# A change to a kernel

A Trainium2 kernel in Tile. Each change is traced through the code before it is run; then its result is given, and at the end why.

## The inputs

From the reference program:

~~~python
D_MODEL = 1024
BATCH = 1
SEQ = 512
DEPTH = 2
N_A_LAYERS = (DEPTH + 1) // 2
N_B_LAYERS = DEPTH - N_A_LAYERS
GDN_HEADS = 8
GDN_HEAD_DIM = 128
GDN_WIDTH = GDN_HEADS * GDN_HEAD_DIM
GDN_CONV = 4
GDN_CHUNK = 64
NSA_HEADS = 16
NSA_GROUPS = 4
NSA_HPG = NSA_HEADS // NSA_GROUPS
NSA_HEAD_DIM = 64
NSA_WIDTH = NSA_HEADS * NSA_HEAD_DIM
CMP_BLOCK = 32
CMP_STRIDE = 16
CMP_HIDDEN = 2 * NSA_HEAD_DIM
SEL_BLOCK = 64
TOP_N = 16
WINDOW = 512
Q_BLOCK = 128
N_BRANCHES = 3
N_KV_PARTS = 2 * N_BRANCHES
REL_BUCKETS = 32
REL_MAX_DIST = 128
MOE_GROUPS = 4
MOE_EXPERTS_PER_GROUP = 4
MOE_EXPERTS = MOE_GROUPS * MOE_EXPERTS_PER_GROUP
MOE_TOP_K = 2
MOE_HIDDEN = 256
DEEPNORM_ALPHA = (2 * DEPTH) ** 0.25
DEEPNORM_BETA = (8 * DEPTH) ** -0.25
LN_EPS = 1e-5
NORM_EPS = 1e-6
NEG_INF = -1e30
kernel_name = 'hybrid_gdn_nsa_hmoe_deepnorm'
~~~

The reference program's inputs, by name, type and shape:

~~~text
x: float32 [1, 512, 1024]
gdn_w_in: float32 [1, 1024, 4112]
gdn_conv_w: float32 [1, 4, 3072]
gdn_a_log: float32 [1, 8]
gdn_dt_bias: float32 [1, 8]
gdn_norm_w: float32 [1, 128]
gdn_w_o: float32 [1, 1024, 1024]
nsa_w_kv: float32 [1024, 1536]
cmp_k_pos: float32 [32, 64]
cmp_k_w1: float32 [2048, 128]
cmp_k_w2: float32 [128, 64]
cmp_v_pos: float32 [32, 64]
cmp_v_w1: float32 [2048, 128]
cmp_v_w2: float32 [128, 64]
nsa_w_in: float32 [1, 1024, 1072]
nsa_w_o: float32 [1, 1024, 1024]
rel_bias: float32 [32, 16]
ln_mix_g: float32 [2, 1024]
ln_mix_b: float32 [2, 1024]
ln_ffn_g: float32 [2, 1024]
ln_ffn_b: float32 [2, 1024]
moe_w_grp: float32 [2, 1024, 4]
moe_b_grp: float32 [2, 4]
moe_w_rt: float32 [2, 1024, 16]
moe_b_rt: float32 [2, 16]
moe_w_gate: float32 [2, 16, 1024, 256]
moe_w_up: float32 [2, 16, 1024, 256]
moe_w_down: float32 [2, 16, 256, 1024]
~~~

## The kernel

This version passes the check below. Parts that the changes do not touch are left out, as marked.

~~~python
import math
from contextlib import ExitStack
import numpy as _np
import concourse.bacc as _bacc
import concourse.bass as bass
import concourse.tile as _tile
from concourse import mybir
from concourse.bass_utils import run_bass_kernel_spmd as _run
F32 = mybir.dt.float32
F32R = mybir.dt.float32r
F16 = mybir.dt.float16
I32 = mybir.dt.int32
AF = mybir.ActivationFunctionType
OP = mybir.AluOpType
AX = mybir.AxisListType
PSUM = bass.MemoryType.PSUM
DRAM = bass.MemoryType.DRAM
T, D, P = 512, 1024, 128
NT, KC = T // P, D // P
GH = 8
NH, NG, HD = 16, 4, 64
E, EG, EH = 16, 4, 256
CAP = T
HOT = 128
ALPHA = 4.0 ** 0.25
NEG = -1e30
SK = 640
NRAW, NRAW2 = 3, 7
def _consts():
    c = {}
    i = _np.arange(P)
    c["ident"] = _np.eye(P)
    c["triu"] = i[:, None] <= i[None, :]
    c["ones"] = _np.ones((P, P))
    s, t = i[:, None], i[None, :]
    c["m1"] = (s // 64 == t // 64) & (s % 64 < 32) & (t % 64 >= 32)
    c["m2"] = (s < 64) & (t >= 64)
    c["striu"] = s < t
    c["iota"] = _np.broadcast_to(t, (P, P))
    z = _np.zeros((P, P))
    z[:, :EG] = EG - _np.arange(EG)
    z[:, EG:EG + E] = HOT * _np.arange(E)
    z[:, EG + E:EG + E + NT] = i[:, None] + P * _np.arange(NT)
    z[:, 32] = i >= 31
    c["misc"] = z
    return c
def _onehot():
    d = _np.arange(-512, 512)
    n = _np.maximum(d, 0)
    nf = _np.maximum(n, 1).astype(_np.float32)
    large = 16 + (_np.log(nf / _np.float32(16)) / _np.float32(math.log(8.0)) * _np.float32(16)).astype(_np.int32)
    b = _np.where(n < 16, n, _np.minimum(large, 31))
    oh = _np.zeros((33, 1024), _np.float32)
    oh[_np.where(d < 0, 32, b), _np.arange(1024)] = 1.0
    return _np.ascontiguousarray(_np.concatenate([oh, oh[:, ::-1]], 1))
_OH = _onehot()
_C = _consts()
_CN = list(_C)
_CST = _np.ascontiguousarray(_np.concatenate([_np.asarray(_C[k], _np.float32) for k in _CN], 1))
class K:
    def __init__(self, ctx, tc, A, out, dbg=None):
        self.ctx, self.tc, self.nc, self.A, self.out, self.dbg = ctx, tc, tc.nc, A, out, dbg or {}
        self.n = 0
        self.cp = ctx.enter_context(self.pool("cp"))
        self.dr = ctx.enter_context(tc.tile_pool(name="dr", bufs=1, space=DRAM))
# ... lines 66 to 68 left out
        self.cst = self.cp.tile([P, len(_CN) * P], F32, name="cst")
        nc.sync.dma_start(self.cst, A["cst"])
        self.c = {k: self.cst[:, i * P:(i + 1) * P] for i, k in enumerate(_CN)}
        self.ident = self.c["ident"]
        m = self.c["misc"]
        self.c["rowok"] = m[:, 32:33]
        self.c["rev"], self.c["ebase"], self.c["tval"] = m[:, :EG], m[:, EG:EG + E], m[:, EG + E:EG + E + NT]
        self.mh = self.cp.tile([P, 4], F32, name="mh")
        nc.gpsimd.memset(self.mh, -0.5)
        self.one = self.cp.tile([P, 1], F32, name="one")
        nc.gpsimd.memset(self.one, 1.0)
    def pool(self, name, side="left"):
        return self.tc.tile_pool(name=name, bufs=1, side=side, reuse_waits="tile")
    def psum(self, name):
        return self.tc.tile_pool(name=name, bufs=1, space=PSUM, reuse_waits="tile")
    def t(self, pool, shape, tag, dt=F32, bufs=None):
        self.n += 1
        return pool.tile(list(shape), dt, name=f"{tag}_{self.n}", tag=tag, **({} if bufs is None else {"bufs": bufs}))
    def bank(self, tag="mm", bufs=2, dt=F32):
        return self.t(self.ps, [P, 512], tag, dt, bufs)
    def raw(self, src, shape):
        i = self.nraw
        self.nraw += 1
        if self.ring == 2 or self.ring == 3 and i % (NRAW + NRAW2) >= NRAW:
            w = self.t(self.wp2, [P, 2048], "raw2", bufs=NRAW2)
        else:
            w = self.t(self.wp, [P, 2048], "raw", bufs=NRAW)
        v = w[:, :shape[0] * shape[1]].rearrange("p (a b) -> p a b", b=shape[1])
        if isinstance(src, list):
            n = P // len(src)
            for i, a in enumerate(src):
                self.nc.sync.dma_start(v[i * n:(i + 1) * n], a)
        else:
            self.nc.sync.dma_start(v, src)
        return v
    def split(self, dst, src, hi="act", lo="pool"):
        nc = self.nc
        h, l = dst
        if hi == "act":
            nc.scalar.copy(h, src)
        elif hi == "dve":
            nc.vector.tensor_copy(h, src)
        if lo == "both":
            n = src.shape[1] // 2
            nc.vector.tensor_tensor(l[:, :n], src[:, :n], h[:, :n], op=OP.subtract)
            nc.gpsimd.tensor_tensor(l[:, n:], src[:, n:], h[:, n:], op=OP.subtract)
            return
        e = nc.vector if lo == "dve" else nc.gpsimd
        e.tensor_tensor(l, src, h, op=OP.subtract)
    def spl(self, pool, src, n, bufs, lo="pool"):
        a, b = src.shape[1:]
        h = self.t(pool, [P, n], "wh", F32R, bufs)[:, :a * b].rearrange("p (a b) -> p a b", b=b)
        l = self.t(pool, [P, n], "wl", F32R, bufs)[:, :a * b].rearrange("p (a b) -> p a b", b=b)
        self.split((h, l), src, "act", lo)
        return h, l
    def mm3(self, ps, a, b, start, stop):
        nc = self.nc
        nc.tensor.matmul(ps, a[0], b[0], start=start, stop=False)
        nc.tensor.matmul(ps, a[0], b[1], start=False, stop=False)
        nc.tensor.matmul(ps, a[1], b[0], start=False, stop=stop)
    def dump(self, name, ap):
        if name in self.dbg:
            self.nc.sync.dma_start(self.dbg[name], ap)
    def load_xT(self, pool):
        nc, A = self.nc, self.A
        x = self.chunks(pool)
        xs = []
        for tt in range(NT // 2):
            r = self.t(self.wp, [P, 2048], "raw", bufs=NRAW).rearrange("p (a b) -> p a b", b=D)
            nc.sync.dma_start(r, A["x"][0, tt * 2 * P:(tt + 1) * 2 * P, :].rearrange("(a p) b -> p a b", p=P))
            xs += [r[:, a, :].rearrange("p (a k) -> p k a", k=KC) for a in range(2)]
        for k in range(KC):
            ps = self.bank(("mm", "kq", "sm", "o")[k % 4])
            for tt in range(NT):
                nc.tensor.transpose(ps[:, tt * P:(tt + 1) * P], xs[tt][:, k, :], self.ident)
            self.split((x[0][k], x[1][k]), ps, "act", "dve")
        return x
    def chunks(self, pool):
        return tuple([self.t(pool, [P, T], n, F32R, KC) for _ in range(KC)] for n in ("xh", "xl"))
    def proj(self, ps, w, x, c0, m):
        for k in range(KC):
            a = (w[0][:, k, c0:c0 + m], w[1][:, k, c0:c0 + m])
            self.mm3(ps, a, (x[0][k], x[1][k]), k == 0, k == KC - 1)
    def proj_raw(self, pool, ps, raw, x):
        for i in range(2):
            w = self.spl(pool, raw[:, 4 * i:4 * i + 4, :], 4 * P, 3, "dve")
            for k in range(4):
                a = (w[0][:, k, :], w[1][:, k, :])
                kk = 4 * i + k
                self.mm3(ps, a, (x[0][kk], x[1][kk]), kk == 0, kk == KC - 1)
    def gdn(self, xp):
        nc, A, tc = self.nc, self.A, self.tc
        g_left = ExitStack()
        gp = g_left.enter_context(self.pool("gp"))
        t = lambda shape, tag, dt=F32, bufs=1: self.t(gp, shape, tag, dt, bufs)
        w_in = A["gdn_w_in"][0].rearrange("(p k) c -> p k c", k=KC)
        cw = t([P, 4, 24], "cw")
        cwr = t([96, P], "cwr")
        nc.sync.dma_start(cwr, A["gdn_conv_w"][0].rearrange("j (c p) -> (j c) p", p=P))
        ps = self.bank("sm", 2)
# ... lines 169 to 181 left out
        x = self.load_xT(xp)
        wab = self.spl(gp, self.raw(w_in[:, :, 4 * D:4 * D + 16], (KC, 16)), 4 * P, 3, "dve")
        ps = self.bank()
        self.proj(ps[:16, :], wab, x, 0, 16)
# ... lines 186 to 195 left out
        ps = self.bank("sm", 2)
# ... lines 197 to 204 left out
        col = lambda tag: t([P, NT, GH], tag)
        gc, ngc, gl, beta, hbeta, nbegc, kd0, egl = (col(n) for n in
                                                    ("gc", "ngc", "gl", "beta", "hbeta", "nbegc", "kd0", "egl"))
        f = lambda a: a.rearrange("p a b -> p (a b)")
        nc.vector.tensor_copy(f(gc), psc[:, 0:32])
        nc.vector.tensor_scalar(f(ngc), psc[:, 0:32], -1.0, None, op0=OP.mult)
        nc.vector.tensor_copy(f(gl), psc[:, 32:64])
        nc.vector.tensor_tensor(f(kd0), f(gl), f(gc), op=OP.subtract)
        nc.scalar.activation(f(kd0), f(kd0), AF.Exp)
        nc.scalar.activation(f(egl), f(gl), AF.Exp)
        nc.scalar.activation(f(nbegc), f(gc), AF.Exp)
        nc.scalar.activation(beta, gb[:, :, 8:16], AF.Exp)
# ... lines 217 to 226 left out
        S = {}
        grp = lambda part, g: self.raw(w_in[:, :, part * D + g * 2 * P: part * D + (g + 1) * 2 * P], (KC, 2 * P))
        pend = []
        def step(n=1):
            for _ in range(n):
                pend[:] = [a for a in pend if next(a, True) is None]
        def heads(part, g0, g1, after):
            for g in range(g0, g1):
                wcol = grp(part, g)
                for hh in range(2):
                    h = 2 * g + hh
                    ps = self.bank()
                    self.proj_raw(gp, ps, wcol[:, :, hh * P:(hh + 1) * P], x)
                    a = after(h, ps)
                    next(a)
                    step()
                    pend.append(a)
        def conv(part, h, ps, dst):
            ci = part * GH + h
            y = dst if dst is not None else t([P, T], "y2", bufs=2)
            nc.scalar.mul(y, ps, cw[:, 3, ci:ci + 1])
            for j in (1, 2, 3):
                nc.vector.scalar_tensor_tensor(y[:, j:], ps[:, :T - j], cw[:, 3 - j, ci:ci + 1], y[:, j:],
                                               op0=OP.mult, op1=OP.add)
            th = t([P, T], "th", bufs=1)
            nc.scalar.activation(th, y, AF.Tanh, scale=0.5)
            nc.vector.scalar_tensor_tensor(y, th, 1.0, y, op0=OP.add, op1=OP.mult)
            return y
        def on_k(h, ps):
            S[h, "k"] = conv(1, h, ps, t([P, T], "k", bufs=GH))
            yield
            yield from self.gdn_k(t, S, h, S[h, "k"], beta, nbegc, kd0, ngc, d_gc, d_br)
        def on_q(h, ps):
            q = conv(0, h, ps, t([P, T], "q", bufs=GH))
            yield
            self.gdn_q(t, S, h, q, d_gc)
        def on_v(h, ps):
            y = conv(2, h, ps, None)
            yield
            pv = self.bank("kq", 2)
            for j in range(NT):
                nc.tensor.transpose(pv[:, j * P:(j + 1) * P], y[:, j * P:(j + 1) * P], self.ident)
            S[h, "vb"] = vb = t([P, NT, P], "vb", bufs=GH + 1)
            nc.vector.tensor_tensor(vb, pv.rearrange("p (a b) -> p a b", b=P),
                                    hbeta[:, :, h:h + 1].to_broadcast([P, NT, P]), op=OP.mult)
# ... lines 272 to 288 left out
        def on_z(h, ps):
            o = S[h, "o"]
            tz = t([P, T], "th", bufs=1)
            nc.scalar.activation(tz, ps, AF.Tanh, scale=0.5)
            z = t([P, T], "y2", bufs=2)
            nc.vector.scalar_tensor_tensor(z, tz, 1.0, ps, op0=OP.add, op1=OP.mult)
            nc.vector.scalar_tensor_tensor(o, z, nw, o, op0=OP.mult, op1=OP.mult)
            yield
# ... lines 297 to 342 left out
        at = t([P, NT, P], "at", bufs=GH)
        nc.vector.tensor_tensor(at, v4(pkk), e3, op=OP.mult)
        nc.gpsimd.tensor_tensor(at, at, v4(brb), op=OP.mult)
# ... lines 346 to 371 left out
    def gdn_base(self, t):
        nc = self.nc
        V = nc.gpsimd
        NI = GH * NT
# ... lines 376 to 382 left out
        X = b32(Xf)
# ... lines 384 to 409 left out
        at = S[h, "at"]
# ... lines 411 to 413 left out
        def mm(l, r):
            ps = self.bank("kq", 2)
            for j in range(NT):
                nc.tensor.matmul(ps[:, j * P:(j + 1) * P], l[:, j, :], r[:, j, :], start=True, stop=True)
            return v4(ps)
# ... lines 419 to 425 left out
        nc.vector.tensor_tensor(at, xdt, mm(y2, xdt), op=OP.subtract)
        S[h, "xt"] = at
    def gdn_state(self, t, S, heads, egl):
# ... lines 429 to 431 left out
        for h in heads:
            pk = self.bank("kq", 2)
            for j in range(NT):
                nc.tensor.transpose(pk[:, j * P:(j + 1) * P], S[h, "k"][:, j * P:(j + 1) * P], self.ident)
# ... lines 436 to 439 left out
        for j in range(NT):
            c = slice(j * P, (j + 1) * P)
            for h in heads:
# ... lines 443 to 455 left out
                if j < NT - 1:
                    ps = self.bank("sm", 2)[:, :P]
                    nc.tensor.matmul(ps, S[h, "kd"][:, j, :], vn, start=True, stop=True)
                    s = t([P, P], "st", bufs=2 * len(heads))
                    if j:
                        nc.vector.scalar_tensor_tensor(s, st[h], egl[:, j, h:h + 1], ps, op0=OP.mult, op1=OP.add)
                    else:
                        nc.vector.tensor_copy(s, ps)
                    st[h] = s
        for h in heads:
# ... lines 466 to 479 left out
            nc.vector.tensor_tensor(o, pc, o, op=OP.mult)
    def vec_bcast(self, pool, src, tag):
        v = self.t(pool, [P, D], tag)
        self.nc.sync.dma_start(v, src.to_broadcast([P, D]))
        return v
    def ln_stats(self, pool, y, half):
        if half == 0:
            self.lns = self.t(pool, [P, 2, 6], "ln_s", bufs=4)
        self.nc.vector.bn_stats(self.lns[:, half, :], y[:, half * 512:(half + 1) * 512])
        return self.lns
    def layer_norm(self, pool, y, stt, g, b, mix):
        nc = self.nc
# ... lines 492 to 494 left out
        nc.vector.tensor_scalar(rs, mv[:, 1:2], 1e-5, None, op0=OP.add)
        nc.gpsimd.tensor_tensor(rs, rs, self.mh[:, 0:1], op=OP.pow)
        if mix:
            nc.vector.scalar_tensor_tensor(mv[:, 3:4], mv[:, 0:1], -1.0, rs, op0=OP.mult, op1=OP.mult)
            nc.scalar.activation(y, y, AF.Identity, bias=mv[:, 3:4], scale=rs)
            nc.gpsimd.tensor_tensor(y, y, g, op=OP.mult)
            nc.vector.tensor_tensor(y, y, b, op=OP.add)
        else:
            nc.vector.scalar_tensor_tensor(y, y, mv[:, 0:1], g, op0=OP.subtract, op1=OP.mult)
            nc.vector.scalar_tensor_tensor(y, y, rs, b, op0=OP.mult, op1=OP.add)
    def w_o_ln(self, pool, wview, x, res, y, g, b, after):
        nc = self.nc
        st = [self.t(pool, [P, 2, 6], "ln_s", bufs=4) for _ in range(NT)]
        for nh in range(2):
            c = slice(nh * 512, (nh + 1) * 512)
            w = [self.spl(self.sp, self.raw(wview(kq, c), (4, 512)), 2048, 3, "both") for kq in range(2)]
            ps = [self.bank("mm", 4) for _ in range(NT)]
            rr = [res(tt, c) for tt in range(NT)]
            def mms(tt, kq):
                m = slice(tt * P, (tt + 1) * P)
                for k in range(4):
                    kk = kq * 4 + k
                    self.mm3(ps[tt], (x[0][kk][:, m], x[1][kk][:, m]), (w[kq][0][:, k, :], w[kq][1][:, k, :]),
                             kk == 0, kk == KC - 1)
            if nh == 0:
                for tt in range(NT):
                    mms(tt, 0)
            for tt in range(NT):
                for kq in range(1 - nh, 2):
                    mms(tt, kq)
                if nh and tt:
                    after(tt - 1)
                nc.vector.scalar_tensor_tensor(y[:, tt, c], rr[tt], ALPHA, ps[tt], op0=OP.mult, op1=OP.add)
                nc.vector.bn_stats(st[tt][:, nh, :], y[:, tt, c])
                if nh:
                    self.layer_norm(pool, y[:, tt, :], st[tt], g, b, False)
        after(NT - 1)
    def moe_prep(self, mp, layer):
        nc, A = self.nc, self.A
        R = {"layer": layer}
        R["w"] = self.t(mp, [P, KC, EG + E], "wgr")
        nc.sync.dma_start(R["w"][:, :, :EG], A["moe_w_grp"][layer].rearrange("(p k) c -> p k c", k=KC))
        nc.sync.dma_start(R["w"][:, :, EG:], A["moe_w_rt"][layer].rearrange("(p k) c -> p k c", k=KC))
        R["b"] = self.t(mp, [P, EG + E], "bgr")
        nc.sync.dma_start(R["b"][:, :EG], A["moe_b_grp"][layer:layer + 1].to_broadcast([P, EG]))
        nc.sync.dma_start(R["b"][:, EG:], A["moe_b_rt"][layer:layer + 1].to_broadcast([P, E]))
        R["M"] = self.t(mp, [P, NT, E], "rM", F16)
        R["tv"] = self.t(mp, [P, 2, NT, E], "rtv", F16)
# ... lines 543 to 547 left out
        R["ids"] = self.bank("ids", 1)
        return R
    def route(self, R, tt, h):
        nc = self.nc
# ... lines 552 to 558 left out
        ps = self.bank("tp", 3)
# ... lines 560 to 562 left out
    def choose(self, mp, R):
        nc = self.nc
        V = nc.vector
        t = lambda shape, tag, dt=F32, bufs=1: self.t(mp, shape, tag, dt, bufs)
        L = R["L"]
        B, B2 = [P, NT, EG], [P, NT, EG, EG]
        G = L[:, :, :EG]
# ... lines 570 to 574 left out
        def first(dst):
            V.tensor_reduce(wm, w[:, 1], axis=AX.X, op=OP.max)
            V.tensor_tensor(dst, w[:, 1], bc(wm), op=OP.is_equal)
# ... lines 578 to 609 left out
        ps = self.bank("tp", 3)
# ... lines 611 to 616 left out
        for i in range(2):
            V.tensor_tensor(pa[:, i], a12[:, i], rank, op=OP.mult)
        sb, sp = R["sbase"], R["spos"]
        V.tensor_reduce(sp, pa, axis=AX.X, op=OP.add)
        for tt in range(NT):
            self.slot_ids(mp, R, tt, 0, R["ids"][:, tt * E:(tt + 1) * E])
# ... lines 623 to 625 left out
        def rest():
            V.tensor_reduce(gsum, w[:, 0], axis=AX.X, op=OP.add)
            V.scalar_tensor_tensor(rg, p2e, 1.0, gsum, op0=OP.add, op1=OP.mult)
            gate = R["gate"]
            V.reciprocal(gate[:, 0], rg)
            V.tensor_tensor(gate[:, 1], p2e, gate[:, 0], op=OP.mult)
            V.tensor_reduce(sb, pb, axis=AX.X, op=OP.add)
            V.scalar_tensor_tensor(R["slot"], sp, HOT - 1.0, sb, op0=OP.min, op1=OP.add)
            V.scalar_tensor_tensor(R["ghot"], sp, float(HOT), gate, op0=OP.is_lt, op1=OP.mult)
        R["rest"] = rest
    def slot_ids(self, pool, R, tt, j, ps):
        nc = self.nc
        for i in range(2):
            o = self.t(pool, [P, P], "oh16", F16, 4)
            sp = R["spos"][:, i, tt:tt + 1]
            if j:
                pj = self.t(pool, [P, 1], "opj", bufs=2)
                nc.vector.tensor_scalar(pj, sp, float(-j * HOT), None, op0=OP.add)
                sp = pj
            nc.vector.tensor_scalar(o, self.iota16, sp, None, op0=OP.is_equal)
            nc.tensor.matmul(ps, o, R["tv"][:, i, tt, :], start=i == 0, stop=i == 1)
    def expert_weights(self, layer, e):
        A = self.A
        pick = (lambda w: w[layer, e]) if isinstance(e, int) else (
            lambda w: w[layer, bass.ds(e, 1)].rearrange("o a b -> (o a) b"))
        src = [pick(A["moe_w_" + n]) for n in ("gate", "up", "down")]
        g = self.raw(src[0].rearrange("(p k) c -> p k c", k=KC), (KC, EH))
        u = self.raw(src[1].rearrange("(p k) c -> p k c", k=KC), (KC, EH))
        d = self.raw(src[2].rearrange("(p j) c -> p j c", j=2), (2, D))
        return g, u, d
    def expert_split(self, raws):
        nc = self.nc
        g, u, d = raws
        gu = []
        for i in range(2):
            h = self.t(self.sp, [P, 2048], "wh", F32R, 3).rearrange("p (a b c) -> p a b c", a=4, b=2)
            l = self.t(self.sp, [P, 2048], "wl", F32R, 3).rearrange("p (a b c) -> p a b c", a=4, b=2)
            for b, w in ((0, g), (1, u)):
                self.split((h[:, :, b, :], l[:, :, b, :]), w[:, 4 * i:4 * i + 4, :], "act",
                           "pool" if b and i else "dve")
            gu.append((h.rearrange("p a b c -> p a (b c)"), l.rearrange("p a b c -> p a (b c)")))
        return gu, self.spl(self.sp, d, 2048, 3)
    def expert(self, ep, ws, idx, d_h, dst):
        nc = self.nc
        gu, dn = ws
        t = lambda shape, tag, dt=F32, bufs=2: self.t(ep, shape, tag, dt, bufs)
        hg = t([P, D], "hg")
        nc.gpsimd.indirect_dma_start(out=hg, out_offset=None, in_=d_h,
                                     in_offset=bass.IndirectOffsetOnAxis(ap=idx, axis=0))
        hv = hg.rearrange("p (a k) -> p k a", k=KC)
        gh, gl = t([P, KC, P], "hgh", F32R), t([P, KC, P], "hgl", F32R)
        for i in range(2):
            ps = self.bank("tp", 3)
            for k in range(4):
                nc.tensor.transpose(ps[:, k * P:(k + 1) * P], hv[:, 4 * i + k, :], self.ident)
            v = ps.rearrange("p (a b) -> p a b", b=P)
            nc.scalar.copy(gh[:, 4 * i:4 * i + 4, :], v)
            nc.vector.tensor_tensor(gl[:, 4 * i:4 * i + 4, :], v, gh[:, 4 * i:4 * i + 4, :], op=OP.subtract)
        yield
        ps = self.bank("mm", 4)
        for k in range(KC):
            h, l = gu[k // 4]
            self.mm3(ps, (gh[:, k, :], gl[:, k, :]), (h[:, k % 4, :], l[:, k % 4, :]), k == 0, k == KC - 1)
            if k == 3:
                yield
        th = t([P, EH], "eth")
        nc.scalar.activation(th, ps[:, :EH], AF.Tanh, scale=0.5)
        hd = t([P, EH], "ehd")
        nc.vector.scalar_tensor_tensor(hd, th, 1.0, ps[:, :EH], op0=OP.add, op1=OP.mult)
        nc.vector.tensor_tensor(hd, hd, ps[:, EH:], op=OP.mult)
        yield
        pt = self.bank("tp", 3)
        hdv = hd.rearrange("p (a j) -> p j a", j=2)
        for j in range(2):
            nc.tensor.transpose(pt[:, j * P:(j + 1) * P], hdv[:, j, :], self.ident)
        dh, dl = t([P, 2, P], "ehh", F32R), t([P, 2, P], "ehl", F32R)
        v = pt[:, :2 * P].rearrange("p (a b) -> p a b", b=P)
        nc.scalar.mul(dh, v, 0.5)
        nc.vector.scalar_tensor_tensor(dl, v, 0.5, dh, op0=OP.mult, op1=OP.subtract)
        yield
        ye = t([P, D], "ye")
        for n in range(2):
            c = slice(n * 512, (n + 1) * 512)
            ps = self.bank("mm", 4)
            for j in range(2):
                self.mm3(ps, (dh[:, j, :], dl[:, j, :]), (dn[0][:, j, c], dn[1][:, j, c]), j == 0, j == 1)
            (nc.scalar.copy if n else nc.vector.tensor_copy)(ye[:, c], ps)
        nc.sync.dma_start(dst, ye)
    def gather(self, d_y, slot):
        y = self.t(self.wp2, [P, 2, D], "raw2", bufs=NRAW2)
        for i in (1, 0):
            self.nc.gpsimd.indirect_dma_start(out=y[:, i], out_offset=None, in_=d_y,
                                              in_offset=bass.IndirectOffsetOnAxis(ap=slot[:, i], axis=0))
        return y
    def combine(self, h, y, gate):
        nc = self.nc
        nc.scalar.mul(y[:, 1], y[:, 1], gate[:, 1])
        nc.gpsimd.tensor_tensor(y[:, 1], y[:, 1], h, op=OP.add)
        nc.vector.scalar_tensor_tensor(h, y[:, 0], gate[:, 0], y[:, 1], op0=OP.mult, op1=OP.add)
    def moe(self, mp, R, h, d_h):
        nc, A, tc = self.nc, self.A, self.tc
        layer = R["layer"]
        ids = self.t(mp, [P, E], "ids")
        nc.vector.tensor_reduce(ids, R["ids"][:, :NT * E].rearrange("p (t e) -> p e t", e=E), axis=AX.X, op=OP.add)
# ... lines 730 to 732 left out
        ps = self.bank("tp", 3)
# ... lines 734 to 737 left out
        nc.vector.tensor_copy(cmi, cm)
        R["y"] = d_y = self.t(self.dr, [E * HOT, D], f"d_y{layer}")
        d_yo = self.t(self.dr, [E * (CAP - HOT), D], f"d_yo{layer}")
        d_io = self.t(self.dr, [P, CAP // HOT, E], f"d_io{layer}", I32)
        with self.pool("ep", "right") as ep:
            X = {}
            def go(e):
                if e in X:
                    next(X[e], None)
            def start(e):
                if e < E:
                    ws = self.expert_split(self.expert_weights(layer, e))
                    X[e] = self.expert(ep, ws, idx[:, e:e + 1], d_h, d_y[e * HOT:(e + 1) * HOT, :])
                    next(X[e])
            start(0)
# ... lines 753 to 759 left out
            self.ring = 1
            R["pre"]()
            self.ring = 2
            n = nc.values_load(cmi[0:1, 0:1], min_val=0, max_val=T)
            with tc.If(n > HOT):
                for j in range(1, CAP // HOT):
                    pi = self.bank("tp", 3)
                    for tt in range(NT):
                        self.slot_ids(ep, R, tt, j, pi[:, tt * E:(tt + 1) * E])
                    f = self.t(ep, [P, E], "of", bufs=2)
                    nc.vector.tensor_reduce(f, pi[:, :NT * E].rearrange("p (t e) -> p e t", e=E), axis=AX.X, op=OP.add)
                    io = self.t(ep, [P, E], "oi", I32, 2)
                    nc.vector.tensor_copy(io, f)
                    nc.sync.dma_start(d_io[:, j, :], io)
                with tc.For_i(0, E, 1) as e:
                    ws = self.expert_split(self.expert_weights(layer, e))
                    for j in range(1, CAP // HOT):
                        io = self.t(ep, [P, 1], "oi1", I32, 2)
                        nc.sync.dma_start(io, d_io[:, j, bass.ds(e, 1)])
                        for _ in self.expert(ep, ws, io, d_h, d_yo[bass.ds(e * (CAP - HOT) + (j - 1) * HOT, HOT), :]):
                            pass
                f8 = lambda a: a.rearrange("p a b -> p (a b)")
                go, so = self.t(ep, [P, 2, NT], "ogo"), self.t(ep, [P, 2, NT], "oso")
                soi = self.t(ep, [P, 2, NT], "osoi", I32)
                nc.vector.tensor_scalar(f8(so), f8(R["spos"]), -float(HOT), 0.0, op0=OP.add, op1=OP.max)
                nc.vector.scalar_tensor_tensor(f8(soi), f8(R["sbase"]), (CAP - HOT) / HOT, f8(so), op0=OP.mult,
                                               op1=OP.add)
                nc.vector.tensor_tensor(f8(go), f8(R["gate"]), f8(R["ghot"]), op=OP.subtract)
                for tt in range(NT):
                    for i in range(2):
                        y = self.t(ep, [P, D], "hg", bufs=2)
                        nc.gpsimd.indirect_dma_start(out=y, out_offset=None, in_=d_yo,
                                                     in_offset=bass.IndirectOffsetOnAxis(ap=soi[:, i, tt:tt + 1], axis=0))
# ... lines 793 to 795 left out
    def moe_finish(self, pool, R, h, g, b, after):
        nc = self.nc
        ys = [self.gather(R["y"], R["slot"][:, :, tt:tt + 1]) for tt in range(NT)]
        for tt in range(NT):
            self.combine(h[:, tt, :], ys[tt], R["ghot"][:, :, tt:tt + 1])
            st = self.t(pool, [P, 2, 6], "ln_s", bufs=2)
            for i in range(2):
                nc.vector.bn_stats(st[:, i, :], h[:, tt, i * 512:(i + 1) * 512])
            self.layer_norm(pool, h[:, tt, :], st, g, b, False)
            after(tt)
    def nsa_bias(self):
        nc, A = self.nc, self.A
        oh = self.t(self.wp, [P, 2048], "raw", bufs=NRAW)[:33, :]
        nc.sync.dma_start(oh, A["oh"])
        self.nraw += 2
        rows = self.t(self.wp, [P, 2048], "raw", bufs=NRAW)
        rel = rows[:33, 1024:1024 + NH]
        nc.gpsimd.memset(rel, NEG)
        nc.sync.dma_start(rel[0:32, :], A["rel_bias"])
        self.tb = tb = self.t(self.cp, [P, NH, 56], "tb")
        ps = self.bank("sm", 2)
        offs = [16 * u - 31 for u in range(8, -7, -1)] + [256]
        for v, o in enumerate(offs):
            nc.tensor.matmul(ps[:, v * NH:(v + 1) * NH], oh[:, 512 + o:512 + o + P], rel, start=True, stop=True)
        nc.gpsimd.memset(tb, NEG)
# ... lines 821 to 835 left out
    def to_T(self, h, xh, xl, tt):
        nc = self.nc
        hv = h.rearrange("p (a k) -> p k a", k=KC)
        m = slice(tt * P, (tt + 1) * P)
        for i in range(2):
            ps = self.bank("tp", 3)
            for k in range(4):
                nc.tensor.transpose(ps[:, k * P:(k + 1) * P], hv[:, 4 * i + k, :], self.ident)
            v = ps.rearrange("p (a b) -> p a b", b=P)
            nc.scalar.copy(xh[:, 4 * i:4 * i + 4, m], v)
            nc.vector.tensor_tensor(xl[:, 4 * i:4 * i + 4, m], v, xh[:, 4 * i:4 * i + 4, m], op=OP.subtract)
    def dup_split(self, dst, lo, src, half, scale=None):
        nc = self.nc
        r = slice(64 * half, 64 * half + 64)
        nc.scalar.copy(dst[0:64, :], src[r, :])
        nc.scalar.copy(dst[64:128, :], src[r, :])
        nc.vector.tensor_tensor(lo, src[r, :], dst[r, :], op=OP.subtract)
    def nsa_raw(self, part):
        return self.raw(self.A["nsa_w_kv"].rearrange("(p k) c -> p k c", k=KC)[:, :, part * 256:(part + 1) * 256],
                        (KC, 256))
    def value_weights(self, raws):
        wv = []
        for i in range(2):
            hh = self.t(self.sp, [P, 2048], "wh", F32R, 3).rearrange("p (a b c) -> p a b c", a=4, b=2)
            ll = self.t(self.sp, [P, 2048], "wl", F32R, 3).rearrange("p (a b c) -> p a b c", a=4, b=2)
            for b in range(2):
                self.split((hh[:, :, b, :], ll[:, :, b, :]), raws[b][:, 4 * i:4 * i + 4, :], "act", "dve")
            wv.append((hh.rearrange("p a b c -> p a (b c)"), ll.rearrange("p a b c -> p a (b c)")))
        return wv
    def values(self, wv, x, v, tt):
        ps = self.bank("mm", 4)
        m = slice(tt * P, (tt + 1) * P)
        for k in range(KC):
            w = wv[k // 4]
            self.mm3(ps, (x[0][k][:, m], x[1][k][:, m]), (w[0][:, k % 4, :], w[1][:, k % 4, :]), k == 0, k == KC - 1)
        self.nc.scalar.copy(v[:, tt, :], ps)
    def nsa_proj(self, np_, cp, x, raw0, v):
        nc, A, tc = self.nc, self.A, self.tc
        N = {"v": v}
        N["kh"] = {(b, g): self.t(np_, [P, T], f"kh{b}{g}", F32R) for b in range(2) for g in range(NG)}
        N["kl"] = {(b, g): self.t(np_, [64, T], f"kl{b}{g}", F32R) for b in range(2) for g in range(NG)}
        N["q"] = [self.t(np_, [P, T], f"q{i}", F32R) for i in range(NH)]
        N["gate"] = self.t(np_, [P, NT, 48], "gate")
        N["kc"] = self.t(np_, [P, NG, 32], "kc")
        N["vc"] = self.t(np_, [P, NG, HD], "vc")
        with self.pool("npp", "right") as pp:
            t = lambda shape, tag, dt=F32, bufs=1: self.t(pp, shape, tag, dt, bufs)
            win = A["nsa_w_in"][0].rearrange("(p k) c -> p k c", k=KC)
            def cmp_in(part, raw):
                w = self.spl(pp, raw, 2048, 2, "both")
                Z = t([P, NG, T], "Z", bufs=2)
                for gp in range(2):
                    ps = self.bank("mm", 3)
                    self.proj(ps, w, x, gp * P, P)
                    for s in range(2):
                        r = ps[64 * s:64 * s + 64, :]
                        nc.scalar.copy(Z[0:64, 2 * gp + s, :], r)
                        nc.vector.tensor_copy(Z[64:128, 2 * gp + s, 0:T - 1], r[:, 1:])
                return Z
            def cmp_mlp(nm, Z):
                w1 = self.raw(A[f"cmp_{nm}_w1"].rearrange("(c p) m -> p c m", p=P), (16, P))
                w2 = t([P, 2, HD], "w2", bufs=2)
                for s in range(2):
# ... lines 899 to 923 left out
                if nm == "k":
                    nc.tensor.matmul(po[:, :P], w2.rearrange("p a b -> p (a b)"), hid.rearrange("p g n -> p (g n)"),
                                     start=True, stop=True)
                    nc.scalar.mul(N["kc"].rearrange("p g n -> p (g n)"), po[:, :P], 0.5)
                else:
                    h4 = t([P, NG, 4, 32], "hid4")
                    nc.vector.tensor_copy(h4, hid.unsqueeze(2).to_broadcast([P, NG, 4, 32]))
# ... lines 931 to 936 left out
            go(mk)
            mv = cmp_mlp("v", cmp_in(1, self.nsa_raw(1)))
            go(mk)
            go(mv)
            for b, part in enumerate((2, 4)):
                w = self.spl(pp, self.nsa_raw(part), 2048, 2, "both")
                for gp in range(2):
                    ps = self.bank("mm", 3)
                    self.proj(ps, w, x, gp * P, P)
                    for s in range(2):
                        self.dup_split(N["kh"][b, 2 * gp + s], N["kl"][b, 2 * gp + s], ps, s)
                    go(mv if gp else mk)
            wgh, wgl = self.spl(pp, self.raw(win[:, :, D:D + 48], (KC, 48)), 2048, 2)
            ps = self.bank("mm", 3)
            self.proj(ps[:48, :], (wgh, wgl), x, 0, 48)
# ... lines 952 to 956 left out
            for gp in range(2):
                rq = [self.raw(win[:, :, (2 * gp + s) * 256:(2 * gp + s + 1) * 256], (KC, 256)) for s in range(2)]
                for jj in range(2):
                    hh = self.t(pp, [P, 2048], "wh", F32R, 2).rearrange("p (k j s d) -> p k j s d", k=KC, j=2, s=2)
                    ll = self.t(pp, [P, 2048], "wl", F32R, 2).rearrange("p (k j s d) -> p k j s d", k=KC, j=2, s=2)
                    for s in range(2):
                        u = rq[s].rearrange("p k (j d) -> p k j d", d=HD)[:, :, 2 * jj:2 * jj + 2, :]
# ... lines 964 to 990 left out
        ps = self.bank("tp", 3)
# ... lines 992 to 997 left out
        ps = self.bank("tp", 3)
# ... lines 999 to 1017 left out
        ps = self.bank("tp", 3)
# ... lines 1019 to 1022 left out
    def nsa_scores(self, ap, N, head, b, i, bias):
# ... lines 1024 to 1026 left out
        W = (i + 1) * P
        WW = max(W, 256)
        m = slice(i * P, (i + 1) * P)
        ps = self.bank("mm", 3)
# ... lines 1031 to 1042 left out
    def nsa_turn(self, s, PT, i):
        nc = self.nc
        ps = self.bank("tp", 3)
        for j in range(i + 1):
            nc.tensor.transpose(ps[:, j * P:(j + 1) * P], s[:, j * P:(j + 1) * P], self.ident)
        e = nc.vector.tensor_copy if i == 2 else nc.scalar.copy
        e(PT[:, 0:i + 1, i * P:(i + 1) * P], ps[:, :(i + 1) * P].rearrange("p (a b) -> p a b", b=P))
    def nsa_attn(self, ap, cp, N, d_rr, oh, ol):
# ... lines 1051 to 1054 left out
        def turn(gp, j, s, b, i):
            head = 4 * (2 * gp + s) + j
            if i == 0:
                PT[head, b] = self.t(ap, [P, NT, T], "PT", bufs=3)
            self.nsa_turn(S.pop((head, b, i)), PT[head, b], i)
        def values(gp, j, s, b, i):
            if i < NT - 1:
                return
            g = 2 * gp + s
            head = 4 * g + j
            if s == 0 and b == 0:
                po[0] = self.bank("o", 2)
            r = slice(64 * s, 64 * s + 64)
            for kb in range(NT):
                nc.tensor.matmul(po[0][r, kb * P:], N["v"][:, kb, b * 256 + g * HD:b * 256 + (g + 1) * HD],
                                 PT[head, b][:, kb, kb * P:], start=b == 0 and kb == 0, stop=False)
            if b == 1:
                nc.tensor.matmul(po[0][r, :], N["vc"][32 * j:32 * j + 32, g, :], N["pc", g][32 * j:32 * j + 32, :],
                                 start=False, stop=True)
                if s == 1:
                    k = gp * 4 + j
                    self.split((oh[k], ol[k]), po[0], "act", "dve")
        lag = [(turn, 2), (values, 4)]
        for n in range(len(steps) + lag[-1][1]):
            if n < len(steps):
                gp, j, s, b, i = steps[n]
                head = 4 * (2 * gp + s) + j
                if n == 24:
                    pc = [self.nsa_cmp(cp, N, g) for g in (2, 3)]
                if 24 <= n < 48 and n % 4 == 0:
                    next(pc[n // 4 % 2], None)
                if b == 0 and i == 0:
                    bias = self.t(ap, [P, T], "bias", bufs=3)
                    nc.sync.dma_start(bias, bass.AP(tensor=d_rr.tensor, offset=d_rr.offset + head * P * SK + 127,
                                                    ap=[[SK - 1, P], [1, T]]))
                S[head, b, i] = self.nsa_scores(ap, N, head, b, i, bias)
            for f, d in lag:
                if 0 <= n - d < len(steps):
                    f(*steps[n - d])
    def run(self):
        nc, tc, A = self.nc, self.tc, self.A
        for n in ("striu", "ones", "iota", "tval"):
            src = self.c[n]
            v = self.t(self.cp, [P, src.shape[1]], n + "16", F16)
            nc.vector.tensor_copy(v, src)
            setattr(self, n + "16", v)
        self.tval = self.tval16
# ... lines 1102 to 1105 left out
        def block(layer, x, wview, res, d_h, xpool, pre):
            m_, mp = ex(self.pool(f"m{layer}"))
            h = self.t(mp, [P, NT, D], "h")
            r2, self.wp2 = ex(self.pool(f"raw2{layer}"))
            self.ring = 3
            s_, self.sp = ex(self.pool(f"sp{layer}"))
            p_, self.ps = ex(self.psum(f"pm{layer}"))
            o_, op = ex(self.pool(f"wo{layer}", "right"))
            g = self.vec_bcast(op, A["ln_mix_g"][layer:layer + 1], "lng")
            b = self.vec_bcast(op, A["ln_mix_b"][layer:layer + 1], "lnb")
            R = self.moe_prep(mp, layer)
            R["pre"], R["tmp"] = pre, op
            def resid(tt, c):
                r = self.t(op, [P, T], "res", bufs=2)
                nc.sync.dma_start(r, res[tt * P:(tt + 1) * P, c])
                return r
            def after(tt):
                nc.sync.dma_start(d_h[tt * P:(tt + 1) * P, :], h[:, tt, :])
                self.route(R, tt, h)
            self.nraw = 0
            self.w_o_ln(op, wview, x, resid, h, g, b, after)
            self.choose(mp, R)
            self.dump(f"h{2 * layer}", h)
            out(o_)
            out(xpool)
            g_, gp = ex(self.pool(f"g2{layer}"))
            g2 = self.vec_bcast(gp, A["ln_ffn_g"][layer:layer + 1], "lng2")
            b2 = self.vec_bcast(gp, A["ln_ffn_b"][layer:layer + 1], "lnb2")
            self.moe(mp, R, h, d_h)
            def close():
                out(p_)
                out(g_)
                out(s_)
                out(r2)
                out(m_)
            return R, h, g2, b2, close
        xp_, xp = ex(self.pool("xp", "right"))
        with self.psum("psg") as self.ps:
            ohl = self.gdn(xp)
        w = A["gdn_w_o"][0].rearrange("(k p) c -> p k c", p=P)
        pre = []
        def prefetch():
            pre.extend(self.nsa_raw(part) for part in (3, 5, 0))
        R, h, g, b, close = block(0, ohl, lambda kq, c: w[:, kq * 4:kq * 4 + 4, c], A["x"][0], d_h0, xp_, prefetch)
        xp_, xp = ex(self.pool("xp1", "right"))
        xt = self.t(xp, [P, KC, T], "xh", F32R), self.t(xp, [P, KC, T], "xl", F32R)
        x = tuple([a[:, k, :] for k in range(KC)] for a in xt)
        v_, vp = ex(self.pool("vp", "right"))
        v = self.t(vp, [P, NT, 512], "v")
        wv = self.value_weights(pre)
        def finish(tt):
            self.to_T(h[:, tt, :], *xt, tt)
            self.values(wv, x, v, tt)
            nc.sync.dma_start(d_h1[tt * P:(tt + 1) * P, :], h[:, tt, :])
        with self.pool("fin0", "right") as fp:
            self.moe_finish(fp, R, h, g, b, finish)
        self.dump("h1", h)
        close()
        with self.pool("n3") as n3, self.pool("ncp") as ncp, self.psum("psn") as self.ps:
            N = self.nsa_proj(n3, ncp, x, pre[2], v)
            xt = self.t(xp, [P, KC, T], "xh", F32R), self.t(xp, [P, KC, T], "xl", F32R)
            x = tuple([a[:, k, :] for k in range(KC)] for a in xt)
            with self.pool("na") as na:
                self.nsa_attn(na, ncp, N, self.d_sk, x[0], x[1])
        out(v_)
        w = A["nsa_w_o"][0].rearrange("(gp s j p) c -> gp s p j c", gp=2, s=2, j=4)
        R, h, g, b, close = block(1, x, lambda kq, c: [w[kq, s, :, :, c] for s in range(2)], d_h1, d_h2, xp_,
                                  lambda: None)
        with self.pool("fin1", "right") as fp:
# ... lines 1175 to 1177 left out
def body(tc, A, out, dbg=None):
    with ExitStack() as ctx:
        K(ctx, tc, A, out, dbg).run()
_INS = ["x", "gdn_w_in", "gdn_conv_w", "gdn_a_log", "gdn_dt_bias", "gdn_norm_w", "gdn_w_o", "nsa_w_kv", "cmp_k_pos",
# ... lines 1182 to 1184 left out
def kernel(**inputs):
    nc = _bacc.Bacc("TRN2", target_bir_lowering=False, num_devices=1)
    arrays, A = {}, {}
    for name, a in [(n, inputs[n]) for n in _INS] + [("cst", _CST), ("oh", _OH)]:
        a = _np.ascontiguousarray(a)
        arrays[f"in_{name}_dram"] = a
        A[name] = nc.dram_tensor(f"in_{name}_dram", a.shape, mybir.dt.from_np(a.dtype), kind="ExternalInput").ap()
    out = nc.dram_tensor("out_0_dram", (1, T, D), F32, kind="ExternalOutput").ap()
    with _tile.TileContext(nc) as tc:
        body(tc, A, out)
    r = _run(nc, [arrays], core_ids=[0])
    return r.results[0]["out_0_dram"]
~~~

## The check

Each version is built for the chip and then run in the instruction-level simulator with its race detector on. The run must end, and the outputs must be finite and agree with the reference within bounds. A version can fail by a data race, a semaphore race, a deadlock, NaN or inf, wrong values, a read of memory that it has not written, or a refusal by the build. The simulator fills memory that was never written with NaN and refuses most reads of bytes that still belong to an earlier tile. Tile gives a tile its slot at its first write; tiles of one tag take their slots in the order in which the code first writes them, while other ready work may be reordered; a deadlock over slots is found when the kernel is built.

## Change 1, to the kernel above

~~~diff
--- before.py
+++ after.py
@@ -25,7 +25,7 @@
 ALPHA = 4.0 ** 0.25
 NEG = -1e30
 SK = 640
-NRAW, NRAW2 = 3, 7
+NRAW, NRAW2, NSP = 3, 9, 4
 def _consts():
     c = {}
     i = _np.arange(P)
@@ -94,7 +94,11 @@
         else:
             w = self.t(self.wp, [P, 2048], "raw", bufs=NRAW)
         v = w[:, :shape[0] * shape[1]].rearrange("p (a b) -> p a b", b=shape[1])
-        if isinstance(src, list):
+        if isinstance(src, tuple):
+            n = shape[0] // len(src)
+            for i, a in enumerate(src):
+                self.nc.sync.dma_start(v[:, i * n:(i + 1) * n], a)
+        elif isinstance(src, list):
             n = P // len(src)
             for i, a in enumerate(src):
                 self.nc.sync.dma_start(v[i * n:(i + 1) * n], a)
@@ -119,6 +123,13 @@
         a, b = src.shape[1:]
         h = self.t(pool, [P, n], "wh", F32R, bufs)[:, :a * b].rearrange("p (a b) -> p a b", b=b)
         l = self.t(pool, [P, n], "wl", F32R, bufs)[:, :a * b].rearrange("p (a b) -> p a b", b=b)
+        self.split((h, l), src, "act", lo)
+        return h, l
+    def spl2(self, src, lo):
+        sh = src.shape[1:]
+        h, l = (self.t(self.sp, [P, 1024], n, F32R, NSP).rearrange("p (a b) -> p a b", b=sh[-1]) for n in ("wh", "wl"))
+        if len(sh) == 3:
+            h, l = (a.rearrange("p (a c) b -> p a c b", a=sh[0]) for a in (h, l))
         self.split((h, l), src, "act", lo)
         return h, l
     def mm3(self, ps, a, b, start, stop):
@@ -507,14 +518,17 @@
         st = [self.t(pool, [P, 2, 6], "ln_s", bufs=4) for _ in range(NT)]
         for nh in range(2):
             c = slice(nh * 512, (nh + 1) * 512)
-            w = [self.spl(self.sp, self.raw(wview(kq, c), (4, 512)), 2048, 3, "both") for kq in range(2)]
+            w = []
+            for kq in range(2):
+                r = self.raw(wview(kq, c), (4, 512))
+                w += [self.spl2(r[:, 2 * i:2 * i + 2, :], "pool" if i else "dve") for i in range(2)]
             ps = [self.bank("mm", 4) for _ in range(NT)]
             rr = [res(tt, c) for tt in range(NT)]
             def mms(tt, kq):
                 m = slice(tt * P, (tt + 1) * P)
                 for k in range(4):
                     kk = kq * 4 + k
-                    self.mm3(ps[tt], (x[0][kk][:, m], x[1][kk][:, m]), (w[kq][0][:, k, :], w[kq][1][:, k, :]),
+                    self.mm3(ps[tt], (x[0][kk][:, m], x[1][kk][:, m]), [a[:, kk % 2, :] for a in w[kk // 2]],
                              kk == 0, kk == KC - 1)
             if nh == 0:
                 for tt in range(NT):
@@ -649,22 +663,15 @@
         pick = (lambda w: w[layer, e]) if isinstance(e, int) else (
             lambda w: w[layer, bass.ds(e, 1)].rearrange("o a b -> (o a) b"))
         src = [pick(A["moe_w_" + n]) for n in ("gate", "up", "down")]
-        g = self.raw(src[0].rearrange("(p k) c -> p k c", k=KC), (KC, EH))
-        u = self.raw(src[1].rearrange("(p k) c -> p k c", k=KC), (KC, EH))
-        d = self.raw(src[2].rearrange("(p j) c -> p j c", j=2), (2, D))
-        return g, u, d
+        g, u = (a.rearrange("(p k) c -> p k c", k=KC) for a in src[:2])
+        gu = [self.raw((g[:, 4 * i:4 * i + 4, :], u[:, 4 * i:4 * i + 4, :]), (KC, EH)) for i in range(2)]
+        return gu, self.raw(src[2].rearrange("(p j) c -> p j c", j=2), (2, D))
     def expert_split(self, raws):
-        nc = self.nc
-        g, u, d = raws
         gu = []
-        for i in range(2):
-            h = self.t(self.sp, [P, 2048], "wh", F32R, 3).rearrange("p (a b c) -> p a b c", a=4, b=2)
-            l = self.t(self.sp, [P, 2048], "wl", F32R, 3).rearrange("p (a b c) -> p a b c", a=4, b=2)
-            for b, w in ((0, g), (1, u)):
-                self.split((h[:, :, b, :], l[:, :, b, :]), w[:, 4 * i:4 * i + 4, :], "act",
-                           "pool" if b and i else "dve")
-            gu.append((h.rearrange("p a b c -> p a (b c)"), l.rearrange("p a b c -> p a (b c)")))
-        return gu, self.spl(self.sp, d, 2048, 3)
+        for i in range(4):
+            r = raws[0][i // 2].rearrange("p (a b) c -> p a b c", a=2)
+            gu.append(self.spl2(r[:, :, i % 2 * 2:i % 2 * 2 + 2, :], "pool" if i == 2 else "dve"))
+        return gu, [self.spl2(raws[1][:, j:j + 1, :], "dve" if j else "pool") for j in range(2)]
     def expert(self, ep, ws, idx, d_h, dst):
         nc = self.nc
         gu, dn = ws
@@ -684,8 +691,7 @@
         yield
         ps = self.bank("mm", 4)
         for k in range(KC):
-            h, l = gu[k // 4]
-            self.mm3(ps, (gh[:, k, :], gl[:, k, :]), (h[:, k % 4, :], l[:, k % 4, :]), k == 0, k == KC - 1)
+            self.mm3(ps, (gh[:, k, :], gl[:, k, :]), [a[:, :, k % 2, :] for a in gu[k // 2]], k == 0, k == KC - 1)
             if k == 3:
                 yield
         th = t([P, EH], "eth")
@@ -708,7 +714,7 @@
             c = slice(n * 512, (n + 1) * 512)
             ps = self.bank("mm", 4)
             for j in range(2):
-                self.mm3(ps, (dh[:, j, :], dl[:, j, :]), (dn[0][:, j, c], dn[1][:, j, c]), j == 0, j == 1)
+                self.mm3(ps, (dh[:, j, :], dl[:, j, :]), [a[:, 0, c] for a in dn[j]], j == 0, j == 1)
             (nc.scalar.copy if n else nc.vector.tensor_copy)(ye[:, c], ps)
         nc.sync.dma_start(dst, ye)
     def gather(self, d_y, slot):
@@ -854,20 +860,13 @@
         return self.raw(self.A["nsa_w_kv"].rearrange("(p k) c -> p k c", k=KC)[:, :, part * 256:(part + 1) * 256],
                         (KC, 256))
     def value_weights(self, raws):
-        wv = []
-        for i in range(2):
-            hh = self.t(self.sp, [P, 2048], "wh", F32R, 3).rearrange("p (a b c) -> p a b c", a=4, b=2)
-            ll = self.t(self.sp, [P, 2048], "wl", F32R, 3).rearrange("p (a b c) -> p a b c", a=4, b=2)
-            for b in range(2):
-                self.split((hh[:, :, b, :], ll[:, :, b, :]), raws[b][:, 4 * i:4 * i + 4, :], "act", "dve")
-            wv.append((hh.rearrange("p a b c -> p a (b c)"), ll.rearrange("p a b c -> p a (b c)")))
-        return wv
+        return [self.spl2(raws[i // 2].rearrange("p (a b) c -> p a b c", a=2)[:, :, i % 2 * 2:i % 2 * 2 + 2, :], "dve")
+                for i in range(4)]
     def values(self, wv, x, v, tt):
         ps = self.bank("mm", 4)
         m = slice(tt * P, (tt + 1) * P)
         for k in range(KC):
-            w = wv[k // 4]
-            self.mm3(ps, (x[0][k][:, m], x[1][k][:, m]), (w[0][:, k % 4, :], w[1][:, k % 4, :]), k == 0, k == KC - 1)
+            self.mm3(ps, (x[0][k][:, m], x[1][k][:, m]), [a[:, :, k % 2, :] for a in wv[k // 2]], k == 0, k == KC - 1)
         self.nc.scalar.copy(v[:, tt, :], ps)
     def nsa_proj(self, np_, cp, x, raw0, v):
         nc, A, tc = self.nc, self.A, self.tc
@@ -1145,7 +1144,10 @@
         w = A["gdn_w_o"][0].rearrange("(k p) c -> p k c", p=P)
         pre = []
         def prefetch():
-            pre.extend(self.nsa_raw(part) for part in (3, 5, 0))
+            wkv = A["nsa_w_kv"].rearrange("(p k) c -> p k c", k=KC)
+            for i in range(2):
+                pre.append(self.raw(tuple(wkv[:, 4 * i:4 * i + 4, p * 256:(p + 1) * 256] for p in (3, 5)), (KC, 256)))
+            pre.append(self.nsa_raw(0))
         R, h, g, b, close = block(0, ohl, lambda kq, c: w[:, kq * 4:kq * 4 + 4, c], A["x"][0], d_h0, xp_, prefetch)
         xp_, xp = ex(self.pool("xp1", "right"))
         xt = self.t(xp, [P, KC, T], "xh", F32R), self.t(xp, [P, KC, T], "xl", F32R)
~~~

### Trace

1. Hunks in order.
- Constants: NRAW2 goes 7 to 9, NSP = 4 is new (tags "raw2", "wh", "wl").
- `raw`: a tuple source issues one DMA per block of the middle dimension.
- `spl2`: new, `wh`/`wl` tiles of [P,1024] in `self.sp`, NSP slots each.
- `w_o_ln`: four split pairs per nh, indexed by `kk // 2`, `kk % 2`.
- `expert_weights`/`expert_split`: gate and up halves share a raw tile; six split pairs per expert (four gu, two dn).
- `expert`: operands from `gu[k // 2]` and `dn[j]`.
- `value_weights`/`values`: four split pairs from two raws.
- `prefetch`: two tuple raws for parts 3 and 5, then part 0.

2. Space. Each raw2 slot is 2048*4 = 8192 bytes per partition, so two more add 16384. The sp pool held 2 tags * 3 * 8192 = 49152 and now holds 2 * 4 * 4096 = 32768. The net change while both pools are open is 0 bytes.

3. Does the tuple branch place rows rightly? `n = shape[0] // len(src)` = 8 // 2 = 4. Trip i=0 writes v[:,0:4] from gate chunks 4i..4i+3, and trip i=1 writes v[:,4:8] from up. All 2048 columns are written. The later view `"p (a b) c -> p a b c", a=2` gives a = matrix and b = chunk within the half. Destination partitions stay on dim 0, as the Trainium skill on DMA demands.

4. Indices in expert_split: i=0 takes raw 0, b 0:2, chunks 0,1; i=1 takes b 2:4, chunks 2,3; i=3 takes raw 1, b 2:4, chunks 6,7. In `expert`, k=0 reads gu[0] at 0, k=3 reads gu[1] at 1, k=7 reads gu[3] at 1. The operand is [P,2,256], gate then up, so ps[:, :EH] is gate and ps[:, EH:] is up. Numerically this matches the former order.

5. Operand form: the moving operand is now a [P,2,256] view with a step of 512 elements between halves, while `ps` is [P,512]. The element count is 512 on both sides, one PSUM bank. The Trainium skill does not say whether the builder insists on equal ranks; the printed lines do not settle that either. It remains a small risk of refusal and no finding rests on it.

6. spl2 shapes: for sh = (2,512) b=512 gives [P,2,512]; for (2,2,256) b=256 gives [P,4,256], then [P,2,2,256]; for (1,1024) it gives [P,1,1024]. All hold 1024 elements. `split` writes h on ACT, and l on DVE or GpSimd from SBUF sources; no GpSimd operand is in PSUM. h is written before l reads it, a dependency that Tile tracks.

7. w_o_ln: kk = 0..7 reads w[kk//2] at kk%2; w[0],w[1] come from kq=0 and w[2],w[3] from kq=1. Each nh keeps four pairs live, exactly NSP. For nh=1 the first pair waits for the last read of w[0] in nh=0, which is `mms(NT-1, 0)` and depends on nothing from nh=1. That wait ends.

8. value_weights: four pairs live through `values` for tt=0..3, four slots. The raws come through `ring = 1` from tag "raw": three tiles, three slots, with pre[2] kept for nsa_proj. The count is unchanged and fits.

9. Straight-line experts: six pairs, four slots. Question: can dn[0] ever get a slot? gu[0] is read only at k=0 and k=1 of this expert's one pass. Those matmuls need gh, gl and a "mm" bank, nothing from dn. After them slot 0 frees and dn[0] is written; after k=3, dn[1]. Pair 0 of the next expert then takes the slot of gu[2] after k=5. The copies are held back until slots are free while the matmuls proceed, as other ready work may be reordered. The driving loop is partly left out (753 to 759), but one use per `start` is what `X[e]` shows. No cycle is visible in that path.

10. The overflow path: `with tc.For_i(0, E, 1) as e:` makes `ws = self.expert_split(...)` once, then `for j in range(1, CAP // HOT)` runs `self.expert(ep, ws, ...)`. CAP // HOT = 512 // 128 = 4, so j = 1, 2, 3, and each pass reads all of ws. Now gu[0] is last read in pass j=3, not in pass 1. Before the change ws was 2 gu pairs + 1 dn pair = 3 pairs in 3 slots, so every tile was resident throughout. Now it is 6 pairs in 4 slots.

11. Running the slots of "wh": gu[0]→0, gu[1]→1, gu[2]→2, gu[3]→3. dn[0] is the fifth tile; its first write is `nc.scalar.copy(h, src)` and needs one of slots 0..3. The earliest release of any is gu[0], after the k=0,1 matmuls of pass j=3. Could pass 3's gu matmuls run ahead of pass 1's down matmuls? Tag "mm" settles this: its tiles in code order are pass 1 gu, pass 1 n=0, pass 1 n=1, pass 2 gu, and so on. First writes of one tag follow code order. Pass 1 n=0 has its first write in `self.mm3(ps, (dh..., dl...), [a[:, 0, c] for a in dn[j]], ...)` with j=0, which reads dn[0]. So pass 3's gu bank cannot be first written before dn[0] exists.

12. The cycle is therefore: dn[0] waits for gu[0]'s slot; that slot waits for pass 3's gu matmul; that matmul waits for its "mm" tile's turn behind pass 1's n=0 tile; that tile's first write waits for dn[0]. A second chain supports this: by tag order pass 2's gu needs pass 1's down banks first too. "wl" has the same count. Reordering ready work cannot open it, since no member is ready. The same pattern holds in both layers' moe calls.

13. Whether a token count above HOT occurs at run time is beside the point: `tc.If(n > HOT)` and the loop body are always traced and scheduled, so slot allocation for them happens in the build.

14. Raw tiles in that path: three per expert, at ring 2, nine raw2 slots; each is released after its splits. The d raw waits on the stuck dn splits, yet nothing else there holds up. In moe_finish four gathers of raw2 need four of nine slots.

15. Weighing: indices, space, tuple DMA and value weights close. The view rank of step 5 is a minor unknown that would show as a refusal. The certain fault is the overflow loop: six weight pairs live over three passes in four slots, a cycle on every schedule. The forecast is that the build stops with a deadlock over the "wh" slots.

Verdict before the run: it deadlocks (chance of passing: 4 in 100).

### Result

The version deadlocked.

~~~text
DeadlockException: Deadlock detected!
Tile wh_1398_5607 (needed by I-5609, InstTensorCopy from kernel.py::112) is waiting for a slot of tag 'wh' of pool 'sp0' (bufs=4); all of that tag's slots are held by wh_1390_5591, wh_1392_5595, wh_1394_5599, wh_1396_5603.
If the tiles on a line above must be live at the same time, raise bufs= for their tag or give some of them another tag.
  line 1195, in kernel: with _tile.TileContext(nc) as tc:
~~~

## Trying a fix

Step 10 found this fault and step 12 closed its cycle: `wh_1398_5607` is `dn[0]`, and `wh_1390_5591` through `wh_1396_5603` are `gu[0]` to `gu[3]`, filling the bufs=4 of `sp0`. Each overflow pass needs its own six split pairs, so `gu` slots free before `dn` needs them.

~~~diff
--- before.py
+++ after.py
@@ -779,6 +779,7 @@
                     nc.sync.dma_start(d_io[:, j, :], io)
                 with tc.For_i(0, E, 1) as e:
-                    ws = self.expert_split(self.expert_weights(layer, e))
+                    raws = self.expert_weights(layer, e)
                     for j in range(1, CAP // HOT):
+                        ws = self.expert_split(raws)
                         io = self.t(ep, [P, 1], "oi1", I32, 2)
                         nc.sync.dma_start(io, d_io[:, j, bass.ds(e, 1)])
~~~

Each pass reads `gu[0]` for the last time at k=1 and `gu[1]` at k=3, before any down bank, so `dn[0]` and `dn[1]` get slots; the next pass follows in turn. Three raw2 tiles stay live over three passes, within nine slots, and no space is added. NSP and NRAW2 stay as changed. The build had traced the view operands before it stopped, which lowers that risk. A hidden stall at a left-out line or a wrong value remains possible. Chance of passing: 88 in 100.

The patched version passed the check.

The run confirms that the build finds slots throughout and that the outputs agree; it does not show whether any token count entered `tc.If(n > HOT)`, and the patched version was not run on a chip. The patch cures the fault and keeps the finer split. It gives up splitting once per expert: an overflow expert now makes 18 pairs instead of six. The constant `NSP` is another place, at 16384 bytes more per partition for six slots; that was not tried, and the printed lines do not show whether the space is there.

## Why change 1 failed

The deciding rule comes from the check's terms and the code: a slot is reused only after its tile's last read, and tiles of one tag are first written in code order. A set read in several passes must therefore fit its tag whole, when its last read lies behind a tile that still waits. Before the change three pairs in three slots met that rule.

On a chip. The build stops while the instructions are being ordered, so no program exists and nothing reaches a chip.

The trace in hindsight. The forecast was right. Steps 10 to 12 decided it, and they hold. The patched version keeps the [P,2,256] operands, so the doubt in step 5 is settled: the build accepts them. It also keeps the six-pair split for the straight-line experts, which supports step 9, although that step rested partly on left-out lines of `moe`. The trace named no second fault, and the run showed none.

To carry over. When a change cuts a weight set into more tiles than its tag has slots, check every caller for a set that is split once and read whole in each of several passes: where the last pass cannot overtake the first, as here by the order of the "mm" tiles, the tiles must all be live at once, even if a single pass could recycle them.
